# A change to a kernel

A Trainium2 kernel in raw Bass. Each change is traced through the code before it is run; then its result is given, and at the end why.

## The inputs

From the reference program:

~~~python
D_MODEL = 1024
BATCH = 1
SEQ = 256
DEPTH = 2
GRID_W = 64
CTX_LEN = 256
HEAD_DIM = 64
BLK = 128
WINDOW = 128
ROPE_THETA = 10000.0
EPS = 1e-6
NEG = -1e30
N_HEADS_A = 8
N_KV_A = 2
GROUP_A = N_HEADS_A // N_KV_A
N_HEADS_B = 8
N_KV_B = 2
GROUP_B = N_HEADS_B // N_KV_B
QA_W = N_HEADS_A * HEAD_DIM
KVA_W = N_KV_A * HEAD_DIM
QB_W = N_HEADS_B * HEAD_DIM
KVB_W = N_KV_B * HEAD_DIM
IN_AB = QA_W + 2 * KVA_W + QB_W + 2 * KVB_W
AB_SPLITS = (QA_W, QA_W + KVA_W, QA_W + 2 * KVA_W, QA_W + 2 * KVA_W + QB_W, QA_W + 2 * KVA_W + QB_W + KVB_W)
MIX_AB = QA_W + QB_W
N_HEADS_C = 8
DV_C = 2 * HEAD_DIM
IN_C = 3 * N_HEADS_C * DV_C
MIX_C = N_HEADS_C * DV_C
N_GROUPS = 4
EXPERTS_PER_GROUP = 8
N_EXPERTS = N_GROUPS * EXPERTS_PER_GROUP
TOP_K = 2
D_EXPERT = 512
N_EVEN = (DEPTH + 1) // 2
N_ODD = DEPTH // 2
NSA_HEADS = 8
NSA_KV_GROUPS = 2
NSA_HEAD_DIM = 64
NSA_BRANCHES = 3
CMP_BLOCK = 32
CMP_STRIDE = 16
CMP_HIDDEN = 256
SEL_BLOCK = 64
N_SELECT = 16
N_LOCAL = 2
MLA_HEADS = 8
def setup_inputs(seed=0):
    out = dict(first_inputs(seed))
    for name, value in second_inputs(seed + 1).items():
        if name != "x":
            out[name + "_2"] = value
    return out
def setup_inputs(seed=0):
    import zlib
    import numpy as np
    out = dict(_drawn_inputs(seed))
    spreads = {}
    factors = {'norm_mix': 3.235,
     'qn_a': 8.0,
     'kn_a': 8.0,
     'sink_a': 8.0,
     'qn_b': 8.0,
     'kn_b': 8.0,
     'qn_c': 6.568,
     'kn_c': 6.87,
     'lam_c': 2.722,
     'b_group': 5.61,
     'b_expert': 8.0,
     'cmp_pos_k_2': 7.8,
     'mla_q_norm_2': 8.0,
     'mla_kv_norm_2': 3.194,
     'nsa_out_norm_2': 4.353,
     'mla_out_norm_2': 4.192,
     'mlp_norm_2': 2.843}
    for name, (base, spread) in spreads.items():
        noise = np.random.default_rng([zlib.crc32(name.encode()), seed]).standard_normal(out[name].shape)
        drawn = base * np.exp(spread * noise) if base else spread * noise
        out[name] = __import__('jax').numpy.asarray(drawn.astype(out[name].dtype))
    for name, factor in factors.items():
        out[name] = (out[name] * factor).astype(out[name].dtype)
    return out
~~~

## The kernel

This version passes the check below. Parts that the changes do not touch are left out, as marked.

~~~python
from contextlib import ExitStack, contextmanager
import numpy as np
import concourse.bass as bass
from concourse import mybir
P = 128
D = 1024
KB = D // P
DEPTH = 2
SEQ = 256
CTX = 256
TOK = SEQ + CTX
HD = 64
NEG = -1e30
EPS = 1e-6
GROUPS, PER_GROUP, EXPERTS = 4, 8, 32
ROUTES = GROUPS + EXPERTS
SLOTS = 64
PAIRS = EXPERTS // 2
DFF = 4096
MOD_BLOCKS = 6 * D // 512
SCALE = HD ** -0.5
MLA_D = 96
MLA_SCALE = MLA_D ** -0.5
LAM_INIT = 0.8 - 0.6 * float(np.exp(-0.3))
IN2 = 1720
IN2_PAD = 2048
# ... lines 27 to 32 stand in the diff
    ("c", 2 * KB), ("norm_mix", 2 * KB), ("norm_ffn", 2 * KB), ("head_gain", 6 * HD), ("sink", 8), ("lam", 4 * HD),
    ("subln", 1), ("w_route", 2 * KB * ROUTES), ("b_route", 2 * ROUTES), ("attn_norm", 2 * KB), ("q_norm", 4),
    ("kv_norm", 2), ("b_mod", 2 * 6 * KB), ("mix_norm", 2 * KB), ("mlp_norm", 2 * KB), ("pos_k", 32), ("pos_v", 32),
    ("cmp_w2k", 2 * 2 * 128), ("cmp_w2v", 2 * 2 * 64),
]
CONSTS = [
    ("ident", 128), ("cos_ax", 128), ("sin_ax", 128), ("cos_a", 128), ("sin_a", 128), ("cos_b", 64), ("sin_b", 64),
    ("window", 512), ("causal", 128), ("cmp_add", 32), ("cmp_keep", 32), ("before", 128), ("ones", 128),
    ("slot", P), ("rank_e", EXPERTS), ("rank_g", GROUPS), ("fold", 2), ("block_diag", 8),
]
def offsets(spec):
    at, out = 0, {}
    for name, width in spec:
        out[name] = (at, width)
        at += width
    return out, at
def constants():
    c = {}
    part = np.arange(P)
# ... lines 52 to 79 left out
class Slots:
    def __init__(self):
        self.places, self.at, self.count, self.user = EARLY_PLACES, 0, 0, {}
    def resize(self, size):
        self.places, self.at = list(range(size)), 0
    def take(self):
        slot = self.places[self.at % len(self.places)]
        before = self.user.get(slot)
# ... lines 88 to 117 left out
def build(nc, t):
# ... lines 119 to 123 left out
    with ctx:
# ... lines 125 to 129 left out
        ring = sb("ring", [P, RING, CHUNK])
# ... lines 131 to 134 left out
        arena = sb("arena", [P, 18432])
        psum = ctx.enter_context(nc.psum_tensor("psum", [P, 8, 512], f32))
        def pa(name, at=0, width=None):
            o, w = par_at[name]
            return par[:, o + at:o + at + (width or w - at)]
        def co(name, at=0, width=None):
            o, w = con_at[name]
            return con[:, o + at:o + at + (width or w - at)]
        ident = co("ident")
        cpad = sb("cpad", [P, KB, 32])
        modT = [sb(f"modT{l}", [P, 48, 2]) for l in range(DEPTH)]
        mod_sum = sb("mod_sum", [P, 8]).rearrange("p (k r) -> p k r", r=2)
        x_rows = nc.dram_tensor("x_rows", (EXPERTS * SLOTS + P, D), f32).ap()
        gate_rows = nc.dram_tensor("gate_rows", (2 * DEPTH * 2, D), f32).ap().rearrange("(w l r) n -> w l r n", w=2, l=DEPTH)
        gateT = sb("gateT", [16, DEPTH, 2, P])
        slot_base, spill, x_place = sb("slot_base", [P, EXPERTS]), sb("spill", [P, 1]), sb("x_place", [P, 8])
        x_index = sb("x_index", [P, 8], i32)
        scale1 = sb("scale1", [P, 2, KB, 2])
        gain = sb("gain", [P, 2, KB, 2])
        gain8 = sb("gain8", [P, 6, HD])
        nsink = sb("nsink", [P, 8])
        lam = sb("lam", [P, 8])
        sub8 = sb("sub8", [P, 1])
        sumsq = sb("sumsq", [P, 3, 8])
        rstd = sb("rstd", [P, 3, 8])
# ... lines 160 to 166 stand in the diff
        vA = arena[:, 8192:9216].rearrange("p (t n) -> p t n", t=4)
        probs = arena[:, 12288:14336].rearrange("p (b n) -> p b n", b=2)
        probsT = arena[:, 14336:16384].rearrange("p (b n) -> p b n", b=2)
        probs_ab = [arena[:, o:o + 1024] for o in (12288, 13312, 6144, 7168)]
        probs_c = [arena[:, o:o + 1024] for o in (12288, 13312, 2048, 3072)]
        inv_unit = sb("inv_unit", [P, 2, 4, 2])
        inv_rows = arena[:, 16384:16896]
        oA = rows
        qC = arena[:, 0:2048].rearrange("p (h n) -> p h n", h=8)
        kT = arena[:, 4096:8192].rearrange("p (h n) -> p h n", h=8)
        vC = arena[:, 8192:12288].rearrange("p (t n) -> p t n", t=4)
        R = [rows[:, 0, 0:512], rows[:, 0, 512:1024]]
        SQ, TX, TA, TB = rows[:, 1, 0:512], rows[:, 1, 512:1024], rows[:, 2, 0:512], rows[:, 2, 512:1024]
        KDUP = [rows[:, 3, 0:256], rows[:, 3, 256:512]]
        TMP = rows[:, 3, 512:1024]
        xn = arena[:, 0:4096].rearrange("p (t n) -> p t n", t=4)
        xn_of = [arena[:, o:o + 2048].rearrange("p (t n) -> p t n", t=2) for o in (8192, 2048)]
        hrow = arena[:, 0:4096].rearrange("p (t n) -> p t n", t=4)
        facc = arena[:, 4096:8192].rearrange("p (t n) -> p t n", t=4)
# ... lines 186 to 225 left out
        def slot_at(i):
            if i < RING:
                return ring[:, i, :]
            if i < 8:
                return rows[:, 2 * (i - RING):2 * (i - RING) + 2, :].rearrange("p a n -> p (a n)")
# ... lines 231 to 237 left out
        mm_v, v_free = sem("mm_v"), sem("v_free")
# ... lines 239 to 253 left out
        cleared, blanked, x_zeroed, x_placed, x_scattered, x_turned = (sem(n) for n in ("cleared", "blanked", "x_zeroed", "x_placed", "x_scattered", "x_turned"))
        x_fetched = [sem(f"x_fetched{b}") for b in range(2)]
        gate_columns, gate_turned, gate_taken, gate_stored, gate_in = (
# ... lines 257 to 333 left out
        def _(pool):
# ... lines 335 to 369 left out
            def dispatch():
                pool.wait_ge(x_zeroed, 16)
# ... lines 372 to 389 left out
            for l in range(DEPTH):
# ... lines 391 to 400 left out
        def _(act):
# ... lines 402 to 409 left out
            def so_far(sem):
                return own.setdefault(sem.name, Tally(sem)).next()
            def next_bank():
                job[0] += 1
                return psum[:, 4 + (job[0] - 1) % 4, :]
            tile_in = Tally(x_tile)
            def squares(tiles):
                for m, tile in enumerate(tiles):
# ... lines 418 to 427 left out
            def turned_half(r):
                act.wait_ge(gain_ready, 3)
                for k in (2, 6):
                    act.wait_ge(mm_a, jobs.next())
                    bank = next_bank()
                    for j in range(2):
                        inst = act.activation(hT[:, k + j, SEQ * r:SEQ * r + SEQ], bank[:, SEQ * j:SEQ * j + SEQ], ACT.Identity,
                                              bias=modT[1][:, k + j, 1 - r:2 - r], scale=gain[:, 0, k + j, 1 - r:2 - r])
                    inst.then_inc(a_free, 1)
                    act.wait_ge(a_free, so_far(a_free))
            def final_squares():
                for m in range(2):
                    act.wait_ge(x_tile, tile_in.next())
                    act.activation(arena[:, D * m:D * m + D], X[:, 2 + m, :], ACT.Square, accum_out=sumsq[:, 0, m:m + 1]).then_inc(ss_ready, 1)
                    act.wait_ge(ss_ready, so_far(ss_ready))
            def start():
                act.wait_ge(c_in, 16)
                act.wait_ge(zeroed, 1)
                act.activation(cpad[:, :, 0:2], pa("c").rearrange("p (k r) -> p k r", r=2), ACT.Silu).then_inc(c_ready, 1)
                act.wait_ge(c_ready, so_far(c_ready))
                act.wait_ge(x_in, 32)
                for m in range(4):
# ... lines 450 to 458 stand in the diff
                for r in (1, 0)[2 - len(tiles) // 2:]:
                    cols = slice(SEQ * (len(tiles) // 2 - 1 - r), SEQ * (len(tiles) // 2 - r))
                    for k in (2, 6):
                        act.wait_ge(mm_a, jobs.next())
                        bank = next_bank()
                        for j in range(2):
                            inst = act.activation(hT[:, k + j, cols], bank[:, SEQ * j:SEQ * j + SEQ], ACT.Identity,
                                                  bias=modT[n // 2][:, 24 * which + k + j, r:r + 1], scale=gain[:, which, k + j, r:r + 1])
                        inst.then_inc(a_free, 1)
                        act.wait_ge(a_free, so_far(a_free))
            def norm2(g):
                for m in range(2):
                    act.wait_ge(mm_a, jobs.next())
                    bank = next_bank()
                    for j in range(4):
                        inst = act.activation(hT[:, 4 + j, P * m:P * m + P], bank[:, P * j:P * j + P], ACT.Copy, scale=g2[:, g + 4 + j:g + 5 + j])
                    inst.then_inc(a_free, 1)
                squares([2, 3])
# ... lines 477 to 483 left out
            def project2(l):
                act.wait_ge(zeroed, 2)
                def latent_T(m):
                    act.wait_ge(mm_a, jobs.next())
                    bank = next_bank()
# ... lines 489 to 492 left out
                def query_T(m):
                    act.wait_ge(mm_a, jobs.next())
                    act.activation(qT2[:, :, P * m:P * m + P], next_bank().rearrange("p (h n) -> p h n", h=4), ACT.Copy).then_inc(a_free, 1)
                def up_T(dst, m):
                    for j in range(2):
                        act.wait_ge(mm_a, jobs.next())
                        bank = next_bank()
                        act.activation(dst[0:MLA_D, 4 * j:4 * j + 4, P * m:P * m + P],
                                       bank[0:MLA_D, :].rearrange("p (h n) -> p h n", h=4), ACT.Copy).then_inc(a_free, 1)
                def keys_T(which, m):
                    act.wait_ge(mm_a, jobs.next())
                    act.activation(kSD[:, which, :, P * m:P * m + P], next_bank()[:, 0:256].rearrange("p (g n) -> p g n", g=2), ACT.Copy).then_inc(a_free, 1)
                def compressed_T(m):
                    act.wait_ge(mm_a, jobs.next())
                    src = next_bank().rearrange("p (b n o) -> p b n o", b=4, o=2)
# ... lines 508 to 528 left out
                bank = next_bank()
# ... lines 530 to 533 left out
            def mlp():
                for c in range(8):
                    act.wait_ge(mm_a, jobs.next())
                    bank = next_bank()
# ... lines 538 to 542 left out
            def heads_ab():
                for j in range(12):
# ... lines 545 to 547 left out
                    bank = next_bank()
# ... lines 549 to 555 left out
            def heads_c():
                for c in range(4):
                    for tile in range(4) if c >= 2 else (2, 3):
# ... lines 559 to 561 left out
                        bank = next_bank().rearrange("p (h n) -> p h n", h=4)
# ... lines 563 to 593 left out
            def attention_ab():
                def exps(n):
                    g, b = AB_STEPS[n], n % 4
                    act.wait_ge(ab_biased, n + 1)
                    nk, heads = g["nk"], 2 * g["wide"]
                    s = flat(2 * (n % 2))
                    if not g["kind"]:
                        act.activation(esink[:, b, 0:heads], mx[:, b, 0:heads], ACT.Exp)
                    for u in range(heads):
                        inst = act.activation(probs_ab[b][:, nk * u:nk * u + nk], s[:, nk * u:nk * u + nk], ACT.Exp,
                                              bias=nbias[:, b, u:u + 1], accum_out=psums[:, b, u:u + 1])
                    inst.then_inc(ab_exp, 1)
                def evac(n):
                    if AB_STEPS[n]["nk"] == 512:
                        act.wait_ge(ab_turned, n + 1)
                        act.activation(probsT[:, n % 2, 512:1024], psum[:, 5, :], ACT.Copy).then_inc(ab_ta, 1)
                def spread(g):
                    act.wait_ge(ab_spread, g["unit"] + 1)
                    if g["unit"]:
                        act.wait_ge(ab_out, g["unit"])
                    act.activation(inv_rows, psum[:, 7, :], ACT.Copy).then_inc(ab_copied, 1)
                store_gates(0)
                act.wait_ge(blanked, 1)
                act.dma_start(x_rows.rearrange("(a p) n -> p a n", p=P),
                              blank[:, None, :].to_broadcast([P, EXPERTS * SLOTS // P + 1, D])).then_inc(x_zeroed, 16)
                exps(0)
                exps(1)
                for n in range(len(AB_STEPS)):
                    evac(n)
                    if AB_STEPS[n]["last"]:
                        spread(AB_STEPS[n])
                    if n + 2 < len(AB_STEPS):
                        exps(n + 2)
# ... lines 627 to 652 left out
            def outputs_T(nt, gains=None):
                for k in range(1, KB, 2):
                    act.wait_ge(mm_a, jobs.next())
                    bank = next_bank()
# ... lines 657 to 659 left out
            def moe(l):
# ... lines 661 to 669 left out
                for tile in range(nt):
                    for h in range(2):
                        act.wait_ge(mm_a, jobs.next())
                        bank = next_bank()
# ... lines 674 to 725 left out
            attention_ab()
            chunks.n += 24 + 24 + 6
            store_gates(1)
# ... lines 729 to 741 left out
            for l in range(DEPTH):
# ... lines 743 to 752 left out
        def _(dve):
# ... lines 754 to 759 left out
            def so_far(sem):
                return own.setdefault(sem.name, Tally(sem)).next()
            def next_bank():
                job[0] += 1
                return psum[:, (job[0] - 1) % 4, :]
# ... lines 765 to 791 left out
                dve.wait_ge(gain_ready, so_far(gain_ready))
            def mod_rows(c, at=0):
                for x in (c, c + 1):
                    dve.wait_ge(used, chunks.next(2))
                    bank = next_bank()
                    dve.tensor_copy(mrow[:, at + x % 2, :], bank).then_inc(v_free, 1)
                    dve.wait_ge(v_free, so_far(v_free))
                    dve.memset(mark[:, 0:1], 0.0).then_inc(mod_row, 1)
                    dve.wait_ge(mod_row, so_far(mod_row))
            def with_bias(l, c, bank):
                bias = pa("b_mod", at=6 * KB * l, width=6 * KB)[:, 4 * c:4 * c + 4, None].to_broadcast([P, 4, 2])
                parts = bank.rearrange("p (k j n) -> p k n j", k=4, j=4)[:, :, 0:2, :]
                dve.tensor_reduce(mod_sum, parts, AX, ALU.add).then_inc(v_free, 1)
                dve.wait_ge(v_free, so_far(v_free))
                return dve.tensor_tensor(modT[l][:, 4 * c:4 * c + 4, :], mod_sum, bias, ALU.add)
            def mod_columns(l, c):
                for x in (c, c + 1):
                    dve.wait_ge(mm_v, jobs.next())
# ... lines 810 to 824 stand in the diff
                    dve.tensor_scalar(xn[:, m, :], X[:, 4 - nt + m, :], rstd[:, 0, m:m + 1], None, ALU.mult).then_inc(xn_ready, 1)
                    dve.wait_ge(xn_ready, so_far(xn_ready))
            def norm(n, which, tiles):
                dve.wait_ge(gain_ready, n + 1)
                for r in (1, 0)[2 - len(tiles) // 2:]:
                    cols = slice(SEQ * (len(tiles) // 2 - 1 - r), SEQ * (len(tiles) // 2 - r))
                    for k in (0, 4):
                        dve.wait_ge(mm_v, jobs.next())
                        bank = next_bank()
                        for j in range(2):
                            inst = dve.tensor_scalar(hT[:, k + j, cols], bank[:, SEQ * j:SEQ * j + SEQ], gain[:, which, k + j, r:r + 1],
                                                     modT[n // 2][:, 24 * which + k + j, r:r + 1], ALU.mult, ALU.add)
                        inst.then_inc(v_free, 1)
                        dve.wait_ge(v_free, so_far(v_free))
            def scaled_half(r):
                dve.wait_ge(rs_done, norms_done.next())
                for m in (2 * r, 2 * r + 1):
                    dve.tensor_scalar(xn_of[r][:, m - 2 * r, :], X[:, m, :], rstd[:, 0, m:m + 1], None, ALU.mult).then_inc(xn_ready, 1)
                    dve.wait_ge(xn_ready, so_far(xn_ready))
            def turned_half(r):
                for k in (0, 4):
                    dve.wait_ge(mm_v, jobs.next())
                    bank = next_bank()
# ... lines 848 to 865 left out
                dve.wait_ge(v_free, so_far(v_free))
                dve.tensor_tensor(SQ, TX, TX, ALU.mult).then_inc(v_step, 1)
                dve.wait_ge(v_step, so_far(v_step))
                b = 1 + heads_done.n % 2
                dve.tensor_reduce(sumsq[:, b, 0:heads], h64(SQ, n), AX, ALU.add).then_inc(hs_ready, 1)
                dve.wait_ge(hs_ready, so_far(hs_ready))
                heads_done.n += 1
                if keep:
                    dve.tensor_copy(keep[0], TX[:, keep[1]:keep[1] + keep[0].shape[-1]]).then_inc(v_step, 1)
                    dve.wait_ge(v_step, so_far(v_step))
                dve.wait_ge(hs_done, heads_done.value())
                dve.tensor_tensor(h64(TX, n), h64(TX, n), rstd[:, b, 0:heads, None].to_broadcast([P, heads, n]), ALU.mult).then_inc(v_step, 1)
                dve.wait_ge(v_step, so_far(v_step))
                for h0, nh, g in gains:
                    x = h64(TX)[:, h0:h0 + nh, :]
                    inst = dve.tensor_tensor(x, x, gain8[:, g:g + 1, :].to_broadcast([P, nh, HD]), ALU.mult)
                inst.then_inc(v_step, 1)
                dve.wait_ge(v_step, so_far(v_step))
# ... lines 884 to 889 stand in the diff
                        dve.wait_ge(mm_v, jobs.next())
                    bank = next_bank()
                    keep = None
                    if b["v"]:
                        s0, w, d0 = b["v"]
                        keep = (vA[:, tile, d0:d0 + w], s0)
                    head_norm(bank, b["norm"], keep)
                    r = R[j % 2]
                    if tile >= 2:
                        tab = slice(HD * (tile - 2), HD * (tile - 2) + HD)
                        inst = rope(r, TX, 8, HD, co("cos_ax")[:, tab], co("sin_ax")[:, tab])
                    else:
                        inst = dve.tensor_copy(r, TX)
                    if b["k"]:
                        inst.then_inc(v_step, 1)
                        dve.wait_ge(v_step, so_far(v_step))
                        k0 = b["k"][0]
                        inst = dve.tensor_copy(KDUP[j % 2].rearrange("p (g s n) -> p g s n", g=2, s=2),
# ... lines 908 to 922 stand in the diff
                scaled_half(0)
                for c in range(6):
                    if c == 1:
                        turned_half(0)
                    tiles = (2, 3) if c < 2 else (0, 1, 2, 3)
                    for tile in tiles:
                        if tile == 3:
                            dve.wait_ge(used, chunks.next(2))
                        else:
                            dve.wait_ge(mm_v, jobs.next())
                        bank = next_bank()
                        if c >= 4:
                            dve.tensor_copy(vC[:, tile, 512 * (c - 4):512 * (c - 4) + 512], bank).then_inc(v_free, 1)
                            dve.wait_ge(v_free, so_far(v_free))
                            continue
                        head_norm(bank, [(0, 8, 4 if c < 2 else 5)])
                        if tile >= 2:
                            tab = slice(HD * (tile - 2), HD * (tile - 2) + HD)
# ... lines 941 to 1031 left out
            def attention_ab():
# ... lines 1033 to 1143 left out
            def outputs_T(nt, gains=None):
                for k in range(0, KB, 2):
                    dve.wait_ge(mm_v, jobs.next())
                    bank = next_bank()
# ... lines 1148 to 1153 left out
            def add_output(which, tiles):
                dve.wait_ge(gate_in, 16 if len(tiles) == 4 else 48)
                for c in range(2):
                    cols = slice(512 * c, 512 * c + 512)
                    for tile in tiles:
# ... lines 1159 to 1162 left out
                        bank = next_bank()
# ... lines 1164 to 1170 left out
            def choose(l, nt):
# ... lines 1172 to 1185 left out
                bank = next_bank()
# ... lines 1187 to 1237 left out
                bank = next_bank()
# ... lines 1239 to 1300 left out
            def moe(l):
                nt = 4 - 2 * l
                tiles = [0, 1, 2, 3][2 * l:]
                scaled_rows(nt)
                norm(2 * l + 1, 1, tiles)
                choose(l, nt)
                dve.wait_ge(cleared, l + 1)
                def selector(dst, e0, weigh, signal):
                    d = dst[:, 0:nt, :].rearrange("p t (e s) -> p t e s", e=2)
                    for e in range(2):
                        slots = co("slot", width=SLOTS)[:, None, :].to_broadcast([P, nt, SLOTS])
                        col = route[:, 13, 0:nt, bass.ds(e0 + e, 1)].to_broadcast([P, nt, SLOTS])
                        inst = dve.tensor_tensor(d[:, :, e, :], slots, col, ALU.is_equal)
# ... lines 1314 to 1322 left out
                def add_pair():
                    for tile in range(nt):
                        for h in range(2):
                            dve.wait_ge(mm_v, jobs.next())
                            bank = next_bank()
# ... lines 1328 to 1330 left out
                def places():
# ... lines 1332 to 1346 left out
                if l == 0:
                    selector(pick[:, 0], 0, False, True)
                    places()
# ... lines 1350 to 1371 left out
                def pair(b, e0, share_next=True, pick_next=True, ends=False):
# ... lines 1373 to 1377 left out
                    bank = next_bank()
# ... lines 1379 to 1382 left out
                    bank = next_bank()
# ... lines 1384 to 1386 left out
                    bank = next_bank()
# ... lines 1388 to 1396 left out
                    bank = next_bank()
# ... lines 1398 to 1406 left out
                for tile in ORDER[l]:
                    for h in range(2):
# ... lines 1409 to 1411 left out
                        dve.tensor_tensor(f, next_bank(), expert_gate(l, tile)[:, cols], ALU.mult).then_inc(v_free, 1)
# ... lines 1413 to 1422 left out
            def row_T(m, g):
                dve.wait_ge(mm_v, jobs.next())
                scaled_T(hT[:, 0:4, P * m:P * m + P], next_bank(), g).then_inc(v_free, 1)
# ... lines 1426 to 1430 left out
            def mixed_output(l):
                output_T(l, 3)
                dve.wait_ge(mix_done, 2 * l + 2)
                for h in range(2):
                    for m in range(2):
                        for c in range(2):
# ... lines 1437 to 1441 left out
                            dve.scalar_tensor_tensor(x, next_bank(), rstd[:, 1 + m, h:h + 1], x, ALU.mult, ALU.add).then_inc(v_free, 1)
# ... lines 1443 to 1459 left out
            def project2(l):
                def taken(m, n=2):
# ... lines 1462 to 1465 left out
                    return next_bank()
# ... lines 1467 to 1558 left out
            def compress():
                dve.wait_ge(mm_v, jobs.next())
                bank = next_bank()
# ... lines 1562 to 1570 left out
                bank = next_bank()
# ... lines 1572 to 1576 left out
            def mlp(l):
                for c in range(8):
                    dve.wait_ge(used, chunks.next(2))
                    bank = next_bank()
# ... lines 1581 to 1588 left out
                if l + 1 == DEPTH:
                    final_gain()
                for m in range(2):
                    for h in range(2):
# ... lines 1593 to 1596 left out
                        bank = next_bank()
# ... lines 1598 to 1602 left out
                if l + 1 == DEPTH:
                    final_norm(0)
                    return
                dve.memset(mark[:, 0:1], 0.0).then_inc(x_ready, 1)
                dve.wait_ge(x_ready, so_far(x_ready))
            def final_gain():
                dve.wait_ge(final_in, 16)
                dve.tensor_scalar(spare[:, 0:D], spare[:, 0:D], D ** 0.5, None, ALU.mult).then_inc(v_step, 1)
                dve.wait_ge(v_step, so_far(v_step))
            def final_norm(m):
                dve.wait_ge(rs_done, norms_done.next())
                dve.scalar_tensor_tensor(rows[:, m, :], X[:, 2 + m, :], rstd[:, 0, m:m + 1], spare[:, 0:D], ALU.mult, ALU.mult).then_inc(x_ready, 1)
                dve.wait_ge(x_ready, so_far(x_ready))
            init()
            gains2()
            differential()
            scaled_rows(4)
            for c in (0, 2):
                mod_rows(c)
                mod_columns(0, c)
            mod_gains(0, 0)
# ... lines 1624 to 1638 stand in the diff
            heads_c()
            attention_c()
            rms_rows(8, [arena[:, 16384:17408], arena[:, 17408:18432]])
            outputs_T(2, sub8)
            add_output(0, [2, 3])
            moe(1)
            for l in range(DEPTH):
                for m in range(2):
                    row_T(m, G_ATTN + KB * l)
                project2(l)
                compress()
                attention(l, groups_2())
                mixed_output(l)
                mlp(l)
            final_norm(1)
        @block.tensor
        def _(pe):
            v_done, a_done = Tally(v_free), Tally(a_free)
            vi, ai, slots = [0], [0], Slots()
# ... lines 1658 to 1670 left out
            def weights(n):
                out = []
                for _ in range(n):
                    slot, _ = slots.take()
# ... lines 1675 to 1683 left out
                    j = k % 4
                    inst = pe.matmul(out[32 * j:32 * j + 32, :], cpad[:, k, :], w[k], start=k < 4, stop=k >= 4)
                    if signal is used and k == 3:
                        inst.then_inc(used, 1)
                inst.then_inc(signal, 1)
            def folded(out, sums):
                for j in range(4):
                    inst = transpose(out[:, P * j:P * j + P], sums[:, P * j:P * j + P])
                return inst
            def mod_products(c):
                for x in (c, c + 1):
                    w = k512(weights(2))
                    pe.wait_ge(v_free, v_done.value(back=3))
                    bank = v_bank()
                    mod_block(bank, w, used)
            def mod_folds(c, at=0):
                for x in (c, c + 1):
                    pe.wait_ge(mod_row, mixed.next())
                    pe.wait_ge(v_free, v_done.value(back=3))
# ... lines 1703 to 1709 stand in the diff
            def norm(nt):
                for half in range(nt // 2):
                    pe.wait_ge(xn_ready, xn_in.next(2))
                    for k in range(0, KB, 2):
                        if k % 4:
                            pe.wait_ge(a_free, a_done.value(back=3))
                            bank = a_bank()
                        else:
                            pe.wait_ge(v_free, v_done.value(back=3))
                            bank = v_bank()
                        for j in range(2):
                            for m in range(2):
                                inst = transpose(bank[:, SEQ * j + P * m:SEQ * j + P * m + P], xn[:, 2 * half + m, P * (k + j):P * (k + j) + P])
                        inst.then_inc(mm_a if k % 4 else mm_v, 1)
            def turned_half(r):
                pe.wait_ge(xn_ready, xn_in.next(2))
                for k in range(0, KB, 2):
                    if k % 4:
                        pe.wait_ge(a_free, a_done.value(back=3))
# ... lines 1729 to 1743 left out
                        inst = transpose(bank[:, P * j:P * j + P], X[:, 2 + m, P * (4 * h + j):P * (4 * h + j) + P])
                    inst.then_inc(done, 1)
            def columns512(w, m, last):
                pe.wait_ge(v_free, v_done.value(back=3))
                bank = v_bank()
                for k in range(KB):
                    inst = pe.matmul(bank, hT[:, k, P * m:P * m + P], w[k], start=k == 0, stop=k == KB - 1)
                    if last and k == 3:
                        inst.then_inc(used, 1)
                inst.then_inc(used if last else mm_v, 1)
            def heads(blocks, tiles_of, turn, modulate=False, context_behind=None):
                pe.wait_ge(v_free, v_done.value())
                pe.wait_ge(a_free, a_done.value())
                waiting = []
                for c in range(blocks):
                    if c >= 2 and c - 2 == context_behind:
                        pe.wait_ge(v_free, v_done.value(back=2))
                        pe.wait_ge(a_free, a_done.value(back=2))
# ... lines 1762 to 1774 stand in the diff
                        mod_products(4 + 2 * c)
# ... lines 1776 to 1785 stand in the diff
                b = turn_n[0] % 2
                turn_n[0] += 1
                pe.wait_ge(a_free, a_done.value(back=3))
                bank = a_bank()
                s0, nq, _ = AB[c]["q"]
                for j in range(nq):
                    inst = transpose(bank[:, P * j:P * j + P], R[b][:, s0 + P * j:s0 + P * j + P])
                if AB[c]["k"]:
                    for j in range(2):
                        inst = transpose(bank[:, 256 + P * j:256 + P * j + P], KDUP[b][:, P * j:P * j + P])
                inst.then_inc(mm_a, 1)
            def turn_c(c, tile):
                if c >= 4:
                    return
                pe.wait_ge(rows_ready, rws.next())
                b = turn_n[0] % 2
                turn_n[0] += 1
                pe.wait_ge(a_free, a_done.value(back=3))
# ... lines 1804 to 1885 left out
            def attention_ab():
# ... lines 1887 to 1982 left out
            def output(tiles, rows_in=0):
                nt = len(tiles)
# ... lines 1985 to 2049 left out
            def moe(l):
# ... lines 2051 to 2168 left out
                slots.resize(EXPERT_RING)
# ... lines 2170 to 2178 left out
                slots.resize(RING)
# ... lines 2180 to 2307 left out
                for c in range(16):
                    w = weights(1)[0].rearrange("p (k n) -> p k n", k=2)
                    order = [(f, m) for f in range(2) for m in range(2)]
                    if c == 15:
                        order = [(f, m) for m in range(2) for f in range(2)]
                    for f, m in order:
                        for h in range(2):
                            inst = pe.matmul(banks[2 * m + h], aT[:, 2 * c + f, P * m:P * m + P], w[:, f, 512 * h:512 * h + 512],
                                             start=c == 0 and f == 0, stop=c == 15 and f == 1)
                            if f and m and h:
                                inst.then_inc(used, 1)
                            elif f and c == 15:
                                inst.then_inc(mm_v, 1)
            all4 = [0, 1, 2, 3]
            pe.wait_ge(c_ready, 1)
            pe.wait_ge(consts_in, 16)
            for c in (0, 2):
                mod_products(c)
# ... lines 2326 to 2342 stand in the diff
            heads(6, lambda c: [2, 3] if c < 2 else all4, turn_c, context_behind=0)
            attention_c()
            output([2, 3], 2)
            moe(1)
            for l in range(DEPTH):
                row_T(0)
                row_T(1)
                project2()
                compress()
                attention(l, groups_2())
                mixed_output(l)
                mlp()
        @block.sync
        def _(sp):
            freed = Tally(used)
            slots = Slots()
            def load(src):
                slot, before = slots.take()
                if before is not None:
                    freed.n = before + 1
                    sp.wait_ge(used, freed.value())
                dst = slot_at(slot)[:, 0:src.shape[1] * src.shape[2]].rearrange("p (k n) -> p k n", k=src.shape[1])
                sp.dma_start(dst, src).then_inc(loaded[slot], 16)
            def matrix(w, cols, first=0):
                for c in range(first, cols):
# ... lines 2368 to 2374 stand in the diff
                def chunk(pair, j):
                    expert = bass.ds(2 * pair + j % 2, 1)
                    if j < 8:
                        load(rows_of(t["w1" if j < 4 else "w3"][l, expert], KB, 4 * (j // 2 % 2), 4))
                    else:
                        load(rows_of(t["w2"][l, expert], 4, 2 * ((j - 8) // 2), 2))
                turned = Tally(x_turned)
                def token_rows(pair, b):
                    sp.dma_start(x_slots[b], x_rows[bass.ds(P * pair, P), :]).then_inc(x_fetched[b], 16)
                slots.resize(EXPERT_RING)
                for j in range(EXPERT_RING):
                    if j == RING:
                        sp.wait_ge(x_ready, 1 + l)
                        if l == 0:
                            gate_load(gate[:, 1], 1, 0, 2)
                            gate_load(gate[:, 0, 0:1], 0, 1, 1)
                        else:
                            gate_load(gate[:, 1, 0:1], 1, 1, 1)
                        sp.wait_ge(ss_ready, 2 + 3 * l)
                    chunk(0, j)
                if l == 0:
                    sp.wait_ge(x_scattered, 16 * 8)
                    token_rows(1, 1)
                first, after = slots.count, PAIRS // 2 - 1
                with sp.Fori(0, after) as i:
                    freed.laps, turned.laps = [(i, 24)], [(i, 2)]
                    for j in range(EXPERT_RING, EXPERT_RING + 24):
                        chunk(2 * i + j // 12, j % 12)
                        if l == 0 and j in (11, 23):
                            turned.n = 1 + j // 12
                            sp.wait_ge(x_turned, turned.value())
                            token_rows(2 * i + 2 + j // 12, j // 12)
                    freed.laps = turned.laps = []
                slots.count = first + 24 * after
                slots.user = {s: n + 24 * (after - 1) for s, n in slots.user.items()}
                for j in range(EXPERT_RING, 24):
                    chunk(PAIRS - 2 + j // 12, j % 12)
                slots.resize(RING)
                nt = 4 - 2 * l
                free = Tally(late[l]["free"])
                sp.wait_ge(rounds_ready, l + 1)
                rounds = sp.value_load(late_rounds[0:1, 0:1], min_val=0, max_val=nt)
                free.n = 1
                with sp.If(rounds > 0):
                    freed.n = slots.count
                    sp.wait_ge(used, freed.value())
                    with laps(sp, nt, {free: EXPERTS}):
                        with laps(sp, EXPERTS, {free: 1}) as e:
                            sp.wait_ge(late[l]["free"], free.value())
                            for j in range(6):
# ... lines 2425 to 2429 left out
                                sp.dma_start(dst, src).then_inc(late[l]["loaded"], 16)
                            free.n += 1
                sp.end_ifs()
                sp.wait_ge(late[l]["free"], rounds * EXPERTS + 1)
# ... lines 2434 to 2438 left out
                block_of(*QUERY)
                load(t["w_q_up_2"][l].rearrange("(k p) n -> p k n", p=P))
                load(t["w_kv_up_2"][l].rearrange("(k p) n -> p k n", p=P))
                block_of(*KEYS)
                block_of(*WINDOW)
            def compress(l):
                for h in range(2):
                    for w in ("cmp_w1_k_2", "cmp_w1_v_2"):
                        load(t[w][l, 1024 * h:1024 * h + 1024, :].rearrange("(k p) n -> p k n", p=P))
            def mlp(l):
                matrix(t["w_ff1_2"][l], 8)
                for c in range(16):
                    load(rows256(t["w_ff2_2"][l], c))
            matrix(t["w_mod"][0], 2)
            sp.dma_start(X[:, 2:4, :], t["x"][0].rearrange("(t p) n -> p t n", p=P)).then_inc(x_in, 16)
            sp.dma_start(X[:, 0:2, :], t["ctx"][0].rearrange("(t p) n -> p t n", p=P)).then_inc(x_in, 16)
            matrix(t["w_mod"][0], 4, 2)
            for c in range(3):
# ... lines 2457 to 2467 stand in the diff
            matrix(t["w_out_c"][0], 2)
            experts(1)
            for l in range(DEPTH):
                project2(l)
                compress(l)
                for h in range(2):
                    for c in range(2):
                        load(t["w_out_2"][l, 512 * h:512 * h + 512, 512 * c:512 * c + 512].rearrange("(k p) n -> p k n", p=P))
                mlp(l)
            sp.wait_ge(x_ready, 7)
            sp.dma_start(spare[:, 0:D], t["final_norm_2"].rearrange("(a n) -> a n", a=1).to_broadcast([P, D])).then_inc(final_in, 16)
            for m in range(2):
                sp.wait_ge(x_ready, 8 + m)
                sp.dma_start(t["out"][0, P * m:P * m + P, :], rows[:, m, :]).then_inc(out_done, 16)
            sp.wait_ge(out_done, 32)
def lay_out(inputs):
    g = {k: np.asarray(v) for k, v in inputs.items()}
    def by_feature(v):
# ... lines 2486 to 2510 left out
WEIGHTS = ["x", "ctx", "w_mod", "w_in_ab", "w_out_ab", "w_in_c", "w_out_c", "w1", "w3", "w2",
# ... lines 2512 to 2527 left out
~~~

## The check

Each version is built for the chip and then run in the instruction-level simulator with its race detector on. The run must end, and the outputs must be finite and agree with the reference within bounds. A version can fail by a data race, a semaphore race, a deadlock, NaN or inf, wrong values, a read of memory that it has not written, or a refusal by the build. The simulator fills memory that was never written with NaN and refuses most reads of bytes that still belong to an earlier tile.

## Change 1, to the kernel above

~~~diff
--- before.py
+++ after.py
@@ -27,6 +27,7 @@
 Q2, KC2, VC2, KS2, VS2, KW2, VW2, GA2, CQ2, CKV2, KR2 = 0, 512, 640, 768, 896, 1024, 1152, 1280, 1304, 1560, 1688
 RING = 6
 EXPERT_RING = 8
+MIDDLE_PLACES = [8, 9, 0, 1, 2, 3, 4, 5]
 EARLY_PLACES = [0, 1, 2, 3, 4, 5, 8, 9, 10, 11]
 CHUNK = 4 * 512
 PARAMS = [
@@ -160,7 +161,7 @@
         rstd2 = sb("rstd2", [P, 2])
         mhalf = sb("mhalf", [P, 8])
         nbias, psums, esink, rden, mx = (sb(n, [P, 4, 8]) for n in ("nbias", "psums", "esink", "rden", "mx"))
-        mrow = arena[:, 9216:11264].rearrange("p (b n) -> p b n", b=4)
+        mrow = arena[:, 9216:12288].rearrange("p (b n) -> p b n", b=6)
         blank = arena[:, 17408:18432]
         qT = arena[:, 0:4096].rearrange("p (h n) -> p h n", h=8)
         kD = arena[:, 4096:6144].rearrange("p (g n) -> p g n", g=4)
@@ -450,9 +451,9 @@
                     inst = act.activation(rows[:, m, :], X[:, m, :], ACT.Square, accum_out=sumsq[:, 0, m:m + 1])
                 inst.then_inc(ss_ready, 1)
                 act.wait_ge(ss_ready, so_far(ss_ready))
-            def store_gates(w):
-                act.wait_ge(gate_taken, w + 1)
-                for l in range(DEPTH):
+            def store_gates(l):
+                act.wait_ge(gate_taken, 2 * l + 2)
+                for w in range(2):
                     act.dma_start(gate_rows[w, l].rearrange("r (k p) -> k r p", k=KB), gateT[:, l, w, :]).then_inc(gate_stored, 16)
             def norm(n, which, tiles):
                 act.wait_ge(gain_ready, n + 1)
@@ -810,15 +811,15 @@
                     bank = next_bank()
                     with_bias(l, x, bank).then_inc(v_step, 1)
                     dve.wait_ge(v_step, so_far(v_step))
-            def take_gates(w):
+            def take_gates(l, w):
+                n = 2 * l + w
                 dve.memset(mark[:, 0:1], 0.0).then_inc(gate_columns, 1)
-                dve.wait_ge(gate_columns, w + 1)
-                for l in range(DEPTH):
-                    dve.wait_ge(gate_turned, 2 * w + l + 1)
-                    dve.tensor_copy(gateT[:, l, w, :], next_bank()[0:16, 0:P]).then_inc(v_free, 1)
-                    dve.wait_ge(v_free, so_far(v_free))
+                dve.wait_ge(gate_columns, n + 1)
+                dve.wait_ge(gate_turned, n + 1)
+                dve.tensor_copy(gateT[:, l, w, :], next_bank()[0:16, 0:P]).then_inc(v_free, 1)
+                dve.wait_ge(v_free, so_far(v_free))
                 dve.memset(mark[:, 0:1], 0.0).then_inc(gate_taken, 1)
-                dve.wait_ge(gate_taken, w + 1)
+                dve.wait_ge(gate_taken, n + 1)
             def scaled_rows(nt):
                 dve.wait_ge(rs_done, norms_done.next())
                 for m in range(nt):
@@ -884,6 +885,11 @@
             def heads_ab():
                 for j in range(12):
                     c, tile, b = j // 4, j % 4, AB[j // 4]
+                    if tile == 0 and c:
+                        mod_columns(0, 2 + 2 * c)
+                        mod_columns(1, 2 * c - 2)
+                    if j == 8:
+                        take_gates(0, 0)
                     if tile == 3:
                         dve.wait_ge(used, chunks.next(2))
                     else:
@@ -908,15 +914,14 @@
                                                h64(r[:, k0:k0 + P])[:, :, None, :].to_broadcast([P, 2, 2, HD]))
                     inst.then_inc(rows_ready, 1)
                     dve.wait_ge(rows_ready, so_far(rows_ready))
-                    if tile == 0 and c:
-                        mod_columns(0, 2 + 2 * c)
-                        mod_columns(1, 2 * c - 2)
                     if tile == 3:
                         mod_rows(4 + 2 * c)
                         mod_rows(2 * c, 2)
+                mod_rows(10, 4)
                 mod_columns(0, 8)
                 mod_columns(1, 4)
-                take_gates(0)
+                mod_columns(0, 10)
+                take_gates(0, 1)
                 mod_gains(0, 1)
             def heads_c():
                 j = 0
@@ -1624,15 +1629,15 @@
             norm(0, 0, [0, 1, 2, 3])
             heads_ab()
             attention_ab()
+            mod_rows(6)
+            mod_rows(8, 2)
+            mod_columns(1, 6)
+            mod_columns(1, 8)
+            dve.wait_ge(x_zeroed, 16)
             mod_rows(10)
-            mod_rows(6, 2)
-            mod_columns(0, 10)
-            mod_columns(1, 6)
-            dve.wait_ge(x_zeroed, 16)
-            for c in (8, 10):
-                mod_rows(c)
-                mod_columns(1, c)
-            take_gates(1)
+            mod_columns(1, 10)
+            take_gates(1, 0)
+            take_gates(1, 1)
             add_output(0, [0, 1, 2, 3])
             moe(0)
             turned_half(1)
@@ -1703,7 +1708,7 @@
                     bank = v_bank()
                     folded(bank, mrow[:, at + x % 2, :]).then_inc(mm_v, 1)
             def gate_T(l, w):
-                pe.wait_ge(gate_columns, w + 1)
+                pe.wait_ge(gate_columns, 2 * l + w + 1)
                 pe.wait_ge(v_free, v_done.value(back=3))
                 columns = modT[l][:, 16 + 24 * w:24 + 24 * w, :].rearrange("p k r -> p (k r)")
                 transpose(v_bank()[0:16, 0:P], columns).then_inc(gate_turned, 1)
@@ -1762,13 +1767,15 @@
                     w = k512(weights(2))
                     tiles = tiles_of(c)
                     for tile in tiles:
+                        if modulate and c and tile == tiles[0]:
+                            mod_folds(2 + 2 * c)
+                            mod_folds(2 * c - 2, 2)
+                            if c == 2:
+                                gate_T(0, 0)
                         columns512(w, tile, tile == tiles[-1])
                         if waiting:
                             turn(*waiting.pop())
                         waiting.append((c, tile))
-                        if modulate and c and tile == tiles[0]:
-                            mod_folds(2 + 2 * c)
-                            mod_folds(2 * c - 2, 2)
                     if c == context_behind:
                         turned_half(0)
                     if modulate:
@@ -1776,10 +1783,11 @@
                         mod_products(2 * c)
                 turn(*waiting.pop())
                 if modulate:
+                    mod_products(10)
                     mod_folds(8)
                     mod_folds(4, 2)
-                    for l in range(DEPTH):
-                        gate_T(l, 0)
+                    mod_folds(10, 4)
+                    gate_T(0, 1)
             turn_n = [0]
             def turn_ab(c, tile):
                 pe.wait_ge(rows_ready, rws.next())
@@ -2326,17 +2334,17 @@
                 mod_folds(c)
             norm(4)
             heads(3, lambda c: all4, turn_ab, modulate=True)
+            slots.places, slots.at = MIDDLE_PLACES, 0
+            attention_ab()
+            mod_products(6)
+            mod_products(8)
+            mod_folds(6)
+            mod_folds(8, 2)
             slots.resize(RING)
-            attention_ab()
             mod_products(10)
-            mod_products(6)
             mod_folds(10)
-            mod_folds(6, 2)
-            for c in (8, 10):
-                mod_products(c)
-                mod_folds(c)
-            for l in range(DEPTH):
-                gate_T(l, 1)
+            for w in range(2):
+                gate_T(1, w)
             output(all4)
             moe(0)
             turned_half(1)
@@ -2368,7 +2376,7 @@
                     for src in cols512(w, c):
                         load(src)
             def gate_load(dst, w, l, n):
-                sp.wait_ge(gate_stored, 32 * w + 32)
+                sp.wait_ge(gate_stored, 32 * l + 32)
                 src = gate_rows[w:w + 1, l, 0:n].to_broadcast([P, n, D])
                 sp.dma_start(dst, src).then_inc(gate_in, 16)
             def experts(l):
@@ -2457,11 +2465,13 @@
                 matrix(t["w_in_ab"][0], c + 1, c)
                 matrix(t["w_mod"][0], 6 + 2 * c, 4 + 2 * c)
                 matrix(t["w_mod"][1], 2 * c + 2, 2 * c)
-            slots.resize(RING)
             matrix(t["w_mod"][0], 12, 10)
+            slots.places, slots.at = MIDDLE_PLACES, 0
+            matrix(t["w_mod"][1], 10, 6)
             sp.wait_ge(used, max(slots.user[8], slots.user[9]) + 1)
             gate_load(gate[:, 0], 0, 0, 2)
-            matrix(t["w_mod"][1], 12, 6)
+            slots.resize(RING)
+            matrix(t["w_mod"][1], 12, 10)
             matrix(t["w_out_ab"][0], 2)
             experts(0)
             matrix(t["w_in_c"][0], 6)
~~~

### Trace

1. Hunks in order.
 - `MIDDLE_PLACES` is a new place list.
 - `mrow` grows from 4 to 6 blocks of 512 words, now `arena[:, 9216:12288]`.
 - ACT `store_gates` goes by layer and waits for `gate_taken` 2l+2.
 - DVE `take_gates(l, w)` does one gate per call; `gate_columns`, `gate_turned` and `gate_taken` count to 4.
 - DVE `heads_ab`: the columns move ahead of the first tile's bank, `take_gates(0, 0)` comes at j = 8, and `mod_rows(10, 4)`, `mod_columns(0, 10)` and `take_gates(0, 1)` come at the end.
 - The DVE main sequence after attention is reordered.
 - PE `gate_T` threshold becomes 2l+w+1; `heads` moves the folds, adds `gate_T(0, 0)`, and adds `mod_products(10)` at its end.
 - The PE main sequence uses `MIDDLE_PLACES` and is reordered.
 - SP `gate_load` waits for 32l+32, and its loads are reordered.

2. Do SP and PE take chunks in one order?
 - SP loads w_mod[0] blocks 0..3 (8 chunks). It then does three rounds of w_in_ab (2), w_mod[0] (4) and w_mod[1] (4), reaching 38, and w_mod[0] blocks 10, 11 reach 42.
 - PE runs `mod_products(0)` and `(2)`, three rounds in `heads`, then `mod_products(10)`: also 42.
 - With ten early places, chunks 36, 37 are in slots 8, 9; chunks 38, 39 in slots 10, 11; chunks 40, 41 in slots 0, 1.
 - Both sides then set `MIDDLE_PLACES, 0`. Chunks 42..49 (w_mod[1] blocks 6..9) go to 8, 9, 0, 1, 2, 3, 4, 5, and PE takes the same eight in `mod_products(6)` and `(8)`.
 - Both resize to RING before w_mod[1] blocks 10, 11, in slots 0..3. The orders agree.

3. Can SP block on its own wait?
 - `sp.wait_ge(used, max(slots.user[8], slots.user[9]) + 1)` is used ≥ 44, since the users are 42 and 43.
 - A mod block increments `used` twice, so the value is reached after w_mod[1] block 6.
 - All eight middle chunks are issued before this wait. Their slots' earlier users are chunks 32..37 and 40, 41, consumed before attention. PE therefore reaches block 6 without SP moving, and `mod_products(8)` needs nothing further.
 - `gate_load` then writes `gate[:, 0]`. If slots 8 and 9 lie over `gate`, as this wait suggests, the write follows the release of both.
 - The next load reuses slot 0, whose user is chunk 44, and waits for 45. No cycle.

4. Do DVE and PE count banks alike?
 - For c = 0, PE has four `columns512`, two products of 4, 5 and two of 0, 1. DVE has j = 0..3, `mod_rows(4)` and `mod_rows(0, 2)`.
 - For c = 1, PE folds (4) and (0, 2), then does the columns. DVE at j = 4 runs `mod_columns(0, 4)` and `(1, 0)` before `next_bank` for the head.
 - For c = 2, PE folds (6) and (2, 2), runs `gate_T(0, 0)`, then the columns. DVE at j = 8 runs `mod_columns(0, 6)`, `(1, 2)` and `take_gates(0, 0)`, then the head.
 - At the end PE has products (10), folds (8), (4, 2), (10, 4) and `gate_T(0, 1)`. DVE has `mod_rows(10, 4)`, columns (0, 8), (1, 4), (0, 10) and `take_gates(0, 1)`.
 - Before attention this is four jobs more than formerly, with two gate jobs either way, so the rotation over four banks is unshifted.
 - After attention both do rows 6, 7, 8, 9, then columns 6..9, rows 10, 11, columns 10, 11 and two gates. `mod_row` runs 8, 9, 4, 5, 10, 11 on both sides.

5. Does moving the folds ahead of the pending turn make a cycle?
 - At c = 1 PE still holds turn (0, 3), and `mod_folds(4)` waits for `mod_row`. DVE reaches those rows after j = 3, whose inputs are already issued; the printed lines of j = 3 wait for `hs_done`, which GpSimd raises, not for the turn's evacuation.
 - R[1] is rewritten at j = 5, after `mm_v` for column tile 1. PE issues turn (0, 3) before that tile. The Trainium skill's TensorE page states that MATMULs start and complete in program order, transposes being MATMULs, so the read of R[1] is done.
 - `columns512` at c = 1 comes four fold jobs after the bank's last use and waits with `back=3`. The reduction in `with_bias` increments `v_free` for it. Closed.

6. Is the wider `mrow` free?
 - Words 11264:12288 are new. `vA` ends at 9216, `probs` starts at 12288, and `vC` is written by later heads.
 - Slots 10, 11 have their address in omitted lines. Their last users, chunks 38 and 39, are both halves of block 10. `mod_rows(10, 4)` writes `mrow` blocks 4, 5 only after the `used` of that block, so even an overlap there would be ordered.
 - Would attention overwrite slot 10 or 11 while PE reads? `exps(0)` waits for `ab_biased`, which DVE raises after `heads_ab`, hence after those `used` waits.
 - The omitted clearing of `blank` (17408:18432) is not printed; nothing shown puts a slot there.
 - Rows 4, 5 hold block 10 while 0..3 hold 8, 9 and 4, 5, so no unfolded row is overwritten. The last `mod_rows(10)` reuses rows 0, 1 after `mod_columns(1, 6)` has waited for their folds.

7. Are the gate columns written before each transpose?
 - Gate w = 0 is `modT[l][:, 16:24]`, blocks 4, 5. Gate w = 1 is 40:48, blocks 10, 11.
 - Layer 0 has blocks 4, 5 at j = 4 and `gate_T(0, 0)` at c = 2; blocks 10, 11 precede `take_gates(0, 1)`.
 - Layer 1 has 4, 5 before attention and 10, 11 just before `take_gates(1, 0)`.
 - `gate_columns` reaches 1, 2, 3, 4 in the order (0,0), (0,1), (1,0), (1,1), equal to 2l+w+1 on PE.
 - `mod_gains(0, 1)` still follows `mod_columns(0, 6)` and `(0, 8)`.

8. Can `gate_stored` mislead?
 - `store_gates(0)` waits for `gate_taken` 2, and its two DMAs bring 32. `store_gates(1)` waits for 4, which needs w_mod[1] blocks 10, 11, loaded by SP only after its first wait for 32.
 - Hence increments of the second pair cannot stand in for an unfinished first DMA. The Trainium skill's DMA page warns of exactly such filling when in-flight DMAs share a semaphore.
 - Later, `gate[:, 1]` from layer 0 needs 32, already observed by SP, and both layer 1 loads need 64, the sum of all four.
 - ACT reads `gateT[:, 0]` by DMA while DVE later writes `gateT[:, 1]`: disjoint bytes.

9. Remaining counts. ACT's `24 + 24 + 6` still equals 54 chunks. The `x_zeroed` wait stays before `add_output` and `moe`. The DRAM rows of both gates of a layer are covered by that layer's threshold.

10. Weighing. No printed line yields a race, a cycle or a wrong column. The riskiest new access is weights in slots 8 to 11 while gates and attention use nearby memory. For 8 and 9 the `used` wait before `gate_load` closes it; for 10 and 11 the `used` waits in `mod_rows(10, 4)` do. The omitted slot addresses leave some doubt, but the forecast is a pass.

Verdict before the run: it passes the check (chance of passing: 83 in 100).

### Result

The version passed the check. It also gave the right result on a Trainium2 chip.

## Why change 1 passed

A near version deadlocked:

~~~text
DeadlockException: Deadlock detected!
simulate(): machine quiescent with 9 timeline(s) still parked — deadlock:
  The program has branches, so an instruction said to be still to come may never run.
  Core 0: PE is stuck at I-6442 (EventSemaphore, just before kernel.py:1690): loaded8 (Sem113) is 80 and must be >= 96. Everything found on this core that adds to it has run; SP I-10901 (DMACopy, kernel.py:2373) is the last in program order.
  Core 0: SP is stuck at I-10928 (DMACopy, kernel.py:2373): used (Sem117) is 50 and must be >= 51. PE I-6446 (Matmult, kernel.py:1690) would add 1, but comes 4 instructions after I-6442, where PE is stuck; 219 more instructions would add to it.
[cut]
~~~

From that version to this one:

~~~diff
--- before.py
+++ after.py
@@ -2341,9 +2341,9 @@
             mod_folds(6)
             mod_folds(8, 2)
+            slots.resize(RING)
             mod_products(10)
             mod_folds(10)
             for w in range(2):
                 gate_T(1, w)
-            slots.resize(RING)
             output(all4)
             moe(0)
@@ -2471,7 +2471,6 @@
             sp.wait_ge(used, max(slots.user[8], slots.user[9]) + 1)
             gate_load(gate[:, 0], 0, 0, 2)
-            slots.places, slots.at = MIDDLE_PLACES[2:], 0
+            slots.resize(RING)
             matrix(t["w_mod"][1], 12, 10)
-            slots.resize(RING)
             matrix(t["w_out_ab"][0], 2)
             experts(0)
~~~

It holds because loader and consumer keep separate `Slots()` objects that must change place lists at the same chunk. Chunks 42 to 49 go to `MIDDLE_PLACES` on both sides. Then both reset: `slots.resize(RING)` stands before `mod_products(10)` on PE and before `matrix(t["w_mod"][1], 12, 10)` on SP, so chunks 50 to 53 are slots 0 to 3 for both. That agreement is the easiest thing to break here.

The near version shows it broken. Its SP used `MIDDLE_PLACES[2:]`, putting chunks 50 to 53 in slots 0 to 3. Its PE still walked the eight-place list, which wraps to slot 8 for chunk 50. Slot 8 had received chunks 6, 16, 26, 36 and 42: five loads of 16 make the printed `loaded8` of 80, and PE wanted a sixth, 96. All 50 chunks so far had been consumed (`used` is 50). SP, after its second reset, needed slot 0 back from chunk 50, hence 51, likely at the first load of `w_out_ab`. SP waited for PE, and PE for a sixth load of slot 8 that SP has nowhere left in its program.

The rule comes from the code and the message: both walks must yield the same slot for the same chunk.

The trace in hindsight. The forecast was right. Step 2 decided it: 42 chunks before the switch, eight in the middle list, and a reset on both sides before blocks 10 and 11; step 3 showed SP's wait on slots 8 and 9, which stood before the change and now comes to 44, being reachable. Recounted: no step's conclusion proved false; step 6 only misnames what rows 4 and 5 of `mrow` hold, which is blocks 10 and 11, one each, not block 10 alone. Step 6 rests partly on left-out lines: the addresses of slots 10 and 11, the clearing of `blank`, and where `ab_biased` is raised. The clean run settles those doubts for the simulator; the separate correct result on a chip adds one run without settling every ordering. Step 10 ranked the memory under slots 8 to 11 as the main risk, whereas the near version failed on the list order that step 2 had closed.

To carry over. When a change switches the slot list of a weight ring, number the chunks on the loading and the consuming side and check that each list change falls at the same chunk with the same start position.
